# A change to a kernel

A Trainium2 kernel in Tile. Each change is traced through the code before it is run; then its result is given, and at the end why.

## The inputs

From the reference program:

~~~python
D_MODEL = 1024
BATCH = 1
SEQ = 1024
DEPTH = 1
DEC_BATCH = 8
DEC_SEQ = 4
PAST_LEN = 8192
PAGE_SIZE = 128
H_A = 4
DK_A = 128
DV_A = 128
QK_A = H_A * DK_A
VW_A = H_A * DV_A
QKV_W = 2 * QK_A + VW_A
CONV_A = 4
CHUNK_A = 64
H_B = 4
E_B = 128
DV_B = 128
HE_B = H_B * E_B
VW_B = H_B * DV_B
CHUNK_B = 32
D_FF = 2816
CONV_F = 3
EPS = 1e-6
IN_SPLITS = (QK_A, QK_A, VW_A, H_A, H_A, VW_A, HE_B, HE_B, VW_B, VW_B, D_MODEL, D_MODEL)
N_IN = sum(IN_SPLITS)
kernel_name = "gdn_hgrn2_convffn_hybrid_step"
_drawn_inputs = setup_inputs
def setup_inputs(seed: int = 0) -> dict:
    key = jax.random.key(seed)
    ks = jax.random.split(key, 24)
    f32 = jnp.float32
    def nrm(k, shape, scale):
        return jax.random.normal(k, shape, f32) * scale
    dt_init = jnp.exp(jax.random.uniform(ks[10], (DEPTH, H_A), f32, math.log(1e-3), math.log(1e-1)))
    return {
        "x_prompt": nrm(ks[0], (BATCH, SEQ, D_MODEL), 1.0),
        "x_sample": nrm(ks[1], (DEC_BATCH, DEC_SEQ, D_MODEL), 1.0),
        "cache_conv_qkv": nrm(ks[2], (DEPTH, DEC_BATCH, CONV_A - 1, QKV_W), 1.0),
        "state_delta": nrm(ks[3], (DEPTH, DEC_BATCH, H_A, DK_A, DV_A), 0.05),
        "state_hgrn": nrm(ks[4], (DEPTH, DEC_BATCH, H_B, E_B, DV_B), 0.1),
        "cache_ffn_conv": nrm(ks[5], (DEPTH, DEC_BATCH, CONV_F - 1, D_FF), 1.0),
        "g_attn": 1.0 + nrm(ks[6], (DEPTH, D_MODEL), 0.02),
        "w_in": nrm(ks[7], (DEPTH, D_MODEL, N_IN), D_MODEL ** -0.5),
        "w_conv_a": nrm(ks[8], (DEPTH, CONV_A, QKV_W), CONV_A ** -0.5),
        "a_log": jnp.log(jax.random.uniform(ks[9], (DEPTH, H_A), f32, 1.0, 16.0)),
        "dt_bias": dt_init + jnp.log(-jnp.expm1(-dt_init)),
        "g_out_a": 1.0 + nrm(ks[11], (DEPTH, DV_A), 0.02),
        "w_branch_a": nrm(ks[12], (DEPTH, VW_A, D_MODEL), VW_A ** -0.5),
        "lb_logits": nrm(ks[13], (DEPTH + 1, HE_B), 0.5),
        "g_out_b": 1.0 + nrm(ks[14], (DEPTH, DV_B), 0.02),
        "w_branch_b": nrm(ks[15], (DEPTH, VW_B, D_MODEL), VW_B ** -0.5),
        "w_out": nrm(ks[16], (DEPTH, D_MODEL, D_MODEL), D_MODEL ** -0.5),
        "g_ffn": 1.0 + nrm(ks[17], (DEPTH, D_MODEL), 0.02),
        "w_ffn_gate": nrm(ks[18], (DEPTH, D_MODEL, D_FF), D_MODEL ** -0.5),
        "w_ffn_up": nrm(ks[19], (DEPTH, D_MODEL, D_FF), D_MODEL ** -0.5),
        "w_ffn_conv": nrm(ks[20], (DEPTH, CONV_F, D_FF), CONV_F ** -0.5),
        "w_ffn_down": nrm(ks[21], (DEPTH, D_FF, D_MODEL), D_FF ** -0.5),
        "g_final": 1.0 + nrm(ks[22], (D_MODEL,), 0.02),
    }
def setup_inputs(seed=0):
    import zlib
    import numpy as np
    out = dict(_drawn_inputs(seed))
    spreads = {}
    factors = {'g_out_a': 7.301, 'g_out_b': 8.0, 'g_ffn': 2.76, 'g_final': 2.816}
    for name, (base, spread) in spreads.items():
        noise = np.random.default_rng([zlib.crc32(name.encode()), seed]).standard_normal(out[name].shape)
        drawn = base * np.exp(spread * noise) if base else spread * noise
        out[name] = __import__('jax').numpy.asarray(drawn.astype(out[name].dtype))
    for name, factor in factors.items():
        out[name] = (out[name] * factor).astype(out[name].dtype)
    return out
~~~

## The kernel

This version passes the check below. Parts that the changes do not touch are left out, as marked.

~~~python
from contextlib import ExitStack
import concourse.bass as bass
import concourse.tile as tile
from concourse import mybir
from concourse.masks import make_identity
from concourse._compat import with_exitstack
F32 = mybir.dt.float32
F32R = mybir.dt.float32r
BF16 = mybir.dt.bfloat16
U32 = mybir.dt.uint32
U8 = mybir.dt.uint8
AF = mybir.ActivationFunctionType
ALU = mybir.AluOpType
P = 128
D = 1024
KD = D // P
SEQ = 1024
NBAT = 8
STEP = 4
T = SEQ + NBAT * STEP
NT = 9
NC = 8
BW = 352
NB = 3
NG = 4
GW = 256
H = 4
FF = 2816
# ... lines 29 to 34 stand in the diff
@with_exitstack
def hybrid_step(ctx: ExitStack, tc: tile.TileContext, ins, outs):
    nc = tc.nc
    I = ins
    y_p, y_s, cq_p, dl_p, hg_p, fc_p, cq_s, dl_s, hg_s, fc_s = outs
    PSUM = bass.MemoryType.PSUM
    DRAM = bass.MemoryType.DRAM
    const = ctx.enter_context(tc.tile_pool(name="const", bufs=1))
    hbuf = ctx.enter_context(tc.tile_pool(name="hbuf", bufs=1))
    wpool = ctx.enter_context(tc.tile_pool(name="wpool", bufs=2))
    gp = ctx.enter_context(tc.tile_pool(name="gp", bufs=2))
    psd = ctx.enter_context(tc.tile_pool(name="psd", bufs=4, space=PSUM))
    psm = ctx.enter_context(tc.tile_pool(name="psm", bufs=4, space=PSUM))
    dram = ctx.enter_context(tc.tile_pool(name="dram", bufs=1, space=DRAM))
    def PSD(name="pd"):
        return psd.tile([P, 512], F32, name=name, tag="pd")
    def PSM(name="pm"):
        return psm.tile([P, 512], F32, name=name, tag="pm")
    def hslot(i, shape, dt, name):
        return hbuf.tile(shape, dt, name=name, tag=f"h{i}")
    ident = const.tile([P, P], F32, name="ident")
    make_identity(nc, ident)
    pexp = const.tile([P, 2, 9], F32, name="pexp")
    nc.gpsimd.memset(pexp[:, 0, :], -0.5)
    nc.gpsimd.memset(pexp[:, 1, :], 0.5)
    def power(out, in_, which):
        n, w = in_.shape
        nc.gpsimd.tensor_tensor(out, in_, pexp[:n, which, :w], ALU.pow)
    hhi = hslot(0, [P, KD, T], F32R, "hhi")
    hlo = hslot(1, [P, KD, T], F32R, "hlo")
# ... lines 65 to 75 stand in the diff
                w = ap.shape[-1]
                nc.sync.dma_start(out=raw[:, k0:k0 + nk, :w], in_=ap.rearrange("(k p) n -> p k n", p=P))
                k0 += nk
            split(hi[:, :k0, j * P:j * P + w], lo[:, :k0, j * P:j * P + w], raw[:, :k0, :w], eng)
        return hi, lo
    w_in = I["w_in"].rearrange("l k n -> (l k) n")
    def w_in_pair(c0, c1):
        return load_w([[(KD, w_in[:, c:c + P])] for c in (c0, c1) if c is not None])
    def mm3(ps, whi, wlo, xhi, xlo, ks):
        n = len(ks)
        for q, (kw, kx) in enumerate(ks):
            nc.tensor.matmul(ps, whi[:, kw], xhi[:, kx], start=q == 0, stop=False)
            nc.tensor.matmul(ps, whi[:, kw], xlo[:, kx], start=False, stop=False)
            nc.tensor.matmul(ps, wlo[:, kw], xhi[:, kx], start=False, stop=q == n - 1)
    NS = NBAT * STEP
# ... lines 91 to 98 left out
    def proj_cm(W, j, m, evac, src=None):
        hi, lo = W
        xhi, xlo = src or (hhi, hlo)
        for nb in range(NB):
            ps = PSD()
            bs = slice(nb * BW, (nb + 1) * BW)
            mm3(ps[:m, :BW], hi[:, :, j * P:j * P + m], lo[:, :, j * P:j * P + m], xhi[:, :, bs], xlo[:, :, bs],
                [(k, k) for k in range(KD)])
            evac(nb, ps[:m, :BW])
            yield
# ... lines 109 to 132 left out
    def norm(t, xt, g_bc, work, xn, sq=None):
        n = rows(t)
        ss = work.tile([P, 1], F32, name="ss", bufs=4)
        rs = work.tile([P, 1], F32, name="rs", bufs=4)
        nc.scalar.activation((xn if sq is None else sq)[:n], xt[:n], AF.Square, accum_out=ss[:n])
        nc.vector.tensor_scalar(ss[:n], ss[:n], 1.0 / D, EPS, op0=ALU.mult, op1=ALU.add)
        power(rs[:n], ss[:n], 0)
        nc.vector.scalar_tensor_tensor(xn[:n], xt[:n], rs[:n], g_bc[:n], ALU.mult, ALU.mult)
    def to_cm(t, xn, dst):
        n = rows(t)
        for g in range(2):
            ps = PSM()
            pv = ps.rearrange("p (k n) -> p k n", k=4)
            for k in range(4):
                nc.tensor.transpose(out=pv[:, k, :n], in_=xn[:n, (4 * g + k) * P:(4 * g + k + 1) * P],
                                    identity=ident[:n, :n])
            cs = slice(t * P, t * P + n)
            split(dst[0][:, 4 * g:4 * g + 4, cs], dst[1][:, 4 * g:4 * g + 4, cs], pv[:, :, :n])
# ... lines 151 to 161 left out
    def conv_proj(W, j, width, wT, cacheT, out_cache, dst, dst_s, zp, src=None):
        pad = width - 1
        per = pad + STEP
        zw = pad + SEQ + NBAT * per
        z = zp.tile([P, zw], F32, name="z", tag="z")
        zs = z[:, pad + SEQ:].rearrange("p (b t) -> p b t", t=per)
        nc.gpsimd.memset(z[:, 0:pad], 0.0)
        nc.gpsimd.tensor_copy(zs[:, :, 0:pad], cacheT.rearrange("p (b t) -> p b t", t=pad))
        def ev(nb, ps):
            a = nb * BW
            e = min(a + BW, SEQ)
            nc.scalar.copy(out=z[:, pad + a:pad + e], in_=ps[:, :e - a])
            if nb == NB - 1:
                nc.scalar.copy(out=zs[:, :, pad:], in_=ps[:, e - a:].rearrange("p (b t) -> p b t", t=STEP))
        for i, _ in enumerate(proj_cm(W, j, P, ev, src)):
            if i < NB - 1:
                yield
        nc.gpsimd.tensor_copy(out_cache[:, 0:pad], z[:, SEQ:SEQ + pad])
        nc.gpsimd.tensor_copy(out_cache[:, pad:].rearrange("p (b t) -> p b t", t=pad), zs[:, :, STEP:])
        cw = zw - pad
        co = zp.tile([P, cw], F32, name="co", tag="z")
        nc.vector.tensor_scalar(co, z[:, 0:cw], wT[:, 0:1], None, op0=ALU.mult)
        for q in range(1, width):
            nc.vector.scalar_tensor_tensor(co, z[:, q:q + cw], wT[:, q:q + 1], co, ALU.mult, ALU.add)
        nc.scalar.activation(dst, co[:, :SEQ], AF.Silu)
        cs = co[:, cw - NBAT * per:].rearrange("p (b t) -> p b t", t=per)[:, :, pad:]
        nc.scalar.activation(dst_s.rearrange("p (b t) -> p b t", t=STEP), cs, AF.Silu)
        yield
    def store_conv_cache(src, ntile, r, dst_p, dst_s, pool, tag):
        npad = dst_p.shape[0]
        for k0 in range(0, ntile, 4):
            k1 = min(ntile, k0 + 4)
            w = (k1 - k0) * P
            ps = PSM()
            for k in range(k0, k1):
                nc.tensor.transpose(out=ps[:r, (k - k0) * P:(k - k0 + 1) * P], in_=src[:, k, :], identity=ident)
            rowt = pool.tile([r, 4 * P], F32, name="rowt", tag=tag)
# ... lines 199 to 209 stand in the diff
        t = gp.tile([P, T], F32, name="sl")
        yield from conv_proj(W, j, 4, cwT[:, ti, 24:28], cwT[:, ti, 0:24], cout[:, ti, :], t[:, :SEQ],
                             qkv_s[:, kind, h, :], zp or mp)
        nc.scalar.dma_start(out=qkv_d[kind, h], in_=t[:, :SEQ])
        done.add(("qkv", kind, h))
    start = ExitStack()
    ini = start.enter_context(tc.tile_pool(name="init", bufs=1))
    n1 = start.enter_context(tc.tile_pool(name="n1", bufs=3))
    g_bc = ini.tile([P, D], F32, name="g_bc")
    wab = ini.tile([P, KD, 16], F32R, name="wab")
    rab = ini.tile([P, KD, 8], F32, name="rab")
    xts = {}
    def load_x(t):
        xts[t] = n1.tile([P, D], F32, name="xt", bufs=6)
# ... lines 224 to 243 left out
    def ab_block(nb):
        ps = PSD()
        bs = slice(nb * BW, (nb + 1) * BW)
# ... lines 247 to 251 left out
        nc.scalar.copy(out=abT[:, bs], in_=ps[:16, :BW])
    def rowsT(dst, src, n, r):
        for k0 in range(0, n, 512 // r):
            k1 = min(n, k0 + 512 // r)
            ps = PSM()
            for k in range(k0, k1):
                nc.tensor.transpose(out=ps[:, (k - k0) * r:(k - k0 + 1) * r], in_=src[:r, k * P:(k + 1) * P],
                                    identity=ident[:r, :r])
            nc.vector.tensor_copy(dst[:, k0:k1, :], ps[:, :(k1 - k0) * r].rearrange("p (k r) -> p k r", r=r))
    cw = ini.tile([28, 1536], F32, name="cw")
# ... lines 262 to 291 left out
    ald = const.tile([P, 2, H], F32, name="ald")
    nc.sync.dma_start(out=ald[:, 0, :], in_=I["a_log"].broadcast_to([P, H]))
    nc.sync.dma_start(out=ald[:, 1, :], in_=I["dt_bias"].broadcast_to([P, H]))
    cm1(6)
    next(first[1])
# ... lines 297 to 299 left out
    cm1(8)
    ab_block(2)
    for gen in first:
        for _ in gen:
# ... lines 304 to 310 stand in the diff
    for t in range(NT):
        n = rows(t)
        nc.tensor.transpose(out=pv[:n, t, :], in_=abT[:, t * P:t * P + n], identity=ident[:16, :16])
    nc.vector.tensor_copy(ab[:, :NC, :], pv[:, :NC, 0:8])
    nc.vector.tensor_copy(ab[:32, NC, :], pv[:32, NC, 0:8])
# ... lines 316 to 350 stand in the diff
            s = 1 << l
            nb = 64 // s
            v = lmask[:, l, :].rearrange("p (n r) -> p n r", r=s)
            nc.gpsimd.affine_select(out=v, in_=ones[:, :64].rearrange("p (n r) -> p n r", r=s),
                                    pattern=[[-2 * s, nb], [0, s]], compare_op=ALU.is_ge, fill=0.0, base=0,
                                    channel_multiplier=1)
            nc.gpsimd.affine_select(out=v, in_=v, pattern=[[2 * s, nb], [0, s]], compare_op=ALU.is_ge, fill=0.0,
# ... lines 358 to 369 stand in the diff
    nc.vector.tensor_tensor(lmx, le[:, :, 0], le[:, :, 1], ALU.add)
# ... lines 371 to 384 stand in the diff
        u, y, w, a = (uy[:, k] for k in range(4))
        nc.vector.tensor_tensor(a, ab[:, :, 0:4],
                                ald[:, 1, :].rearrange("p (o h) -> p o h", o=1).broadcast_to([P, NT, H]), ALU.add)
        nc.vector.tensor_scalar(w, a, -1.0, None, op0=ALU.mult)
# ... lines 389 to 392 left out
        nc.vector.scalar_tensor_tensor(y, u, 1.0, y, ALU.subtract, ALU.subtract)
        nc.vector.reciprocal(u, u)
        nc.vector.tensor_tensor(y, y, u, ALU.mult)
        nc.vector.tensor_tensor(w, w, y, ALU.subtract)
        nc.vector.tensor_scalar(a, a, 0.0, None, op0=ALU.max)
        nc.vector.tensor_tensor(a, a, w, ALU.add)
        nc.vector.tensor_tensor(gcol, a, nea.rearrange("p (o h) -> p o h", o=1).broadcast_to([P, NT, H]), ALU.mult)
        for h in range(H):
            hs = slice(32 * h, 32 * h + 32)
# ... lines 402 to 408 stand in the diff
        nc.tensor.matmul(ps[:, 0:32], tri, g8, start=True, stop=True)
        nc.tensor.matmul(ps[:, 32:64], ones, g8, start=True, stop=True)
        nc.tensor.matmul(ps[:, 64:96], ones, gm, start=True, stop=True)
        nc.tensor.matmul(ps[:, 96:97], eem_s[:, 1, :], gb_s[:, 0:1], start=True, stop=True)
        nc.scalar.activation(eG, ps[:, 0:32].rearrange("p (t h) -> p t h", h=H), AF.Exp)
        nc.scalar.activation(eGl, ps[:, 32:64].rearrange("p (t h) -> p t h", h=H), AF.Exp)
        nc.scalar.activation(eGl_s, ps[:, 64:96].rearrange("p (h b) -> p h b", b=NBAT), AF.Exp)
        nc.scalar.activation(eG_s[:, 0:1], ps[:, 96:97], AF.Exp)
        nc.vector.tensor_scalar(neG, eG, -1.0, None, op0=ALU.mult)
        nc.vector.tensor_scalar(eG_s[:, 1:2], eG_s[:, 0:1], -1.0, None, op0=ALU.mult)
        yield
    mixp = ctx.enter_context(ExitStack())
    mp = mixp.enter_context(tc.tile_pool(name="mix", bufs=2))
# ... lines 422 to 432 left out
    def act_work(W, j, func, dst, dst_s, key, post=None):
        t = gp.tile([P, T], F32, name="sl")
        def ev(nb, ps):
            a = nb * BW
            e = min(a + BW, SEQ)
            nc.scalar.activation(t[:, a:e], ps[:, :e - a], func)
            if nb == NB - 1:
                nc.scalar.activation(dst_s, ps[:, e - a:], func)
# ... lines 441 to 450 left out
    def f_work(W, j, h):
        def post(t):
# ... lines 453 to 458 left out
    def ib_work():
        for q in range(2):
            hi, lo = w_in_pair(OFF_IB + q * 256, OFF_IB + q * 256 + P)
# ... lines 462 to 489 left out
    def pair(c0, c1, f0, f1):
        W = w_in_pair(c0, c1)
# ... lines 492 to 496 left out
    def head_post(x, o_sb, ss, eps_t, og, ps_cols):
# ... lines 498 to 508 left out
        for p0 in range(0, npair, 4):
            p1 = min(p0 + 4, npair)
            ps = PSM()
            pv = ps[:, :(p1 - p0) * n].rearrange("p (k t) -> p k t", t=n)
# ... lines 513 to 522 left out
        ps = PSM()
        pv = ps[:, :nk * P].rearrange("p (a h b t) -> p a h b t", a=nk, h=H, t=STEP)
# ... lines 525 to 533 left out
        ps = PSM()
# ... lines 535 to 538 left out
        ks = mp.tile([P, 2, P], F32R, name="ksp", tag="sT", bufs=1)
        ks = [ks[:, 0, :], ks[:, 1, :]]
# ... lines 541 to 568 left out
        c0 = 2 * g
# ... lines 570 to 623 left out
        X = os_tile([P, 8, 32], "X")
# ... lines 625 to 705 left out
                t1 = mp.tile([P, H, P], F32, name="t1", bufs=1)
# ... lines 707 to 747 left out
        ps = PSM()
# ... lines 749 to 762 left out
        ps = PSM()
# ... lines 764 to 780 left out
        ps = PSM()
# ... lines 782 to 784 left out
        ps = PSM()
# ... lines 786 to 789 left out
        ps = PSM()
# ... lines 791 to 793 left out
        ps = yield from sample_products(I["state_delta"], qkv_s[:, 0:2], 2)
        yield 0.3
        yv, t1, ut = mp.tile([P, P], F32, name="yv_s", tag="U2_s", bufs=1), T1("t1_s"), T1("ut_s")
# ... lines 797 to 816 left out
        nc.scalar.activation(kk, f, AF.Copy, bias=1.0, scale=-1.0)
# ... lines 818 to 876 left out
    def hgrn_group(g, St, attn):
# ... lines 878 to 897 left out
        for cc in range(2):
# ... lines 899 to 901 left out
            for h in range(H):
                hs = slice(h * P, (h + 1) * P)
                ch = 2 * h + cc
# ... lines 905 to 926 left out
    def hgrn_sample():
# ... lines 928 to 937 left out
        ps = PSM()
        nc.tensor.transpose(out=ps[:, 0:P], in_=kk, identity=ident)
        nc.scalar.copy(out=kgt, in_=ps[:, 0:P])
        ps = yield from sample_products(I["state_hgrn"], qf_s[:, 0:1], 1)
        yield 0.3
        t1 = T1("t1h", "t1_s")
        nc.scalar.copy(out=t1, in_=ps[:, 0:P])
# ... lines 945 to 963 left out
    for _ in decay_beta():
        for _ in range(4):
# ... lines 966 to 978 left out
    def drive(gen, rate=1.0, every=2):
        i = 0
        while True:
# ... lines 982 to 986 left out
            if side and i % every == 0:
                if next(side[0], None) is None:
                    side.pop(0)
    St = None
    side.append(gdn_sample())
    for g in range(NG):
        St = drive(gdn_group(g, St))
    store_conv_cache(cout, 12, 27, cq_p[0, 0], cq_s.rearrange("l b t c -> (l b t) c"), mp, "z")
    side.append(hgrn_sample())
    attn = mp.tile([P, 8, P], F32, name="attn", tag="kvt", bufs=1)
    nc.gpsimd.memset(attn, 0.0)
    St = None
    for g in range(NG):
        St = drive(hgrn_group(g, St, attn))
# ... lines 1001 to 1011 stand in the diff
            fill.step()
            fill.step()
        nc.sync.dma_start(out=raw[:, x * H:(x + 1) * H, a:b], in_=oT_d[x][:, :, a:b].rearrange("h p t -> p h t"))
# ... lines 1015 to 1026 stand in the diff
    rp = rpx.enter_context(tc.tile_pool(name="res", bufs=3))
# ... lines 1028 to 1064 stand in the diff
                res = rp.tile([P, 2, 256], F32, name="res")
# ... lines 1066 to 1072 stand in the diff
                mm_s(ps[:, :256], ms, hi, lo, [(k, k) for k in range(KD)])
# ... lines 1074 to 1139 stand in the diff
            for q in range(2):
                qs = slice(q * 512, (q + 1) * 512)
# ... lines 1142 to 1170 stand in the diff
_OUTS = [(1, 1024, 1024), (8, 4, 1024), (1, 1, 3, 1536), (1, 1, 4, 128, 128), (1, 1, 4, 128, 128), (1, 1, 2, 2816),
         (1, 8, 3, 1536), (1, 8, 4, 128, 128), (1, 8, 4, 128, 128), (1, 8, 2, 2816)]
def kernel(**inputs):
    import numpy as np
# ... lines 1175 to 1178 left out
    for name in _INS:
        a = np.ascontiguousarray(inputs[name])
        arrays[f"in_{name}"] = a
        ins[name] = nc.dram_tensor(f"in_{name}", a.shape, mybir.dt.from_np(a.dtype), kind="ExternalInput").ap()
    for i, shape in enumerate(_OUTS):
        outs.append(nc.dram_tensor(f"out_{i}", shape, F32, kind="ExternalOutput").ap())
# ... lines 1185 to 1188 left out
~~~

## The check

Each version is built for the chip and then run in the instruction-level simulator with its race detector on. The run must end, and the outputs must be finite and agree with the reference within bounds. A version can fail by a data race, a semaphore race, a deadlock, NaN or inf, wrong values, a read of memory that it has not written, or a refusal by the build. The simulator fills memory that was never written with NaN and refuses most reads of bytes that still belong to an earlier tile. Tile gives a tile its slot at its first write; tiles of one tag take their slots in the order in which the code first writes them, while other ready work may be reordered; a deadlock over slots is found when the kernel is built. The race detector takes semaphore waits and drains, with what follows from them, as order. Queue order serves between TensorE's matmuls and transposes, except in the row-tile case below; on another engine it does not order a compute instruction's write after an earlier compute instruction's read, whatever the distance. It also counts as data races, when nothing orders them, two engines on one PSUM bank and 32-partition quadrant, reads included; two matmuls from different row tiles of one tiling mode into one bank and quadrant; and two Pool instructions in which different Q7 cores both read or both write the same 16 partitions, the cores being counted from each operand's start partition. A wait on an engine's compute instruction covers its earlier compute instructions. Most reads of SBUF or PSUM bytes last written under another tensor's name are refused, padding included.

## Change 1, to the kernel above

~~~diff
--- before.py
+++ after.py
@@ -29,6 +29,9 @@
 NFF = FF // P
 EPS = 1e-6
 OFF_Q, OFF_K, OFF_V, OFF_AB, OFF_OGA = 0, 512, 1024, 1536, 1544
+QT = [(0, 256), (256, 512), (512, 784), (784, T)]
+MID = 512
+QW = 272
 OFF_QB, OFF_FB, OFF_IB, OFF_OGB, OFF_GA, OFF_GB = 2056, 2568, 3080, 3592, 4104, 5128
 def rows(t):
     return P if t < NC else NBAT * STEP
@@ -65,11 +68,15 @@
     def split(hi, lo, src, eng=None):
         nc.scalar.copy(out=hi, in_=src)
         (eng or nc.vector).tensor_tensor(lo, src, hi.bitcast(F32), ALU.subtract)
+    def w8(name):
+        return wpool.tile([P, KD, 256], F32R, name=name, tag="w8", bufs=5)
+    def wraw():
+        return wpool.tile([P, KD, P], F32, name="wraw", bufs=4)
     def load_w(parts, eng=None):
-        hi = wpool.tile([P, KD, 256], F32R, name="whi")
-        lo = wpool.tile([P, KD, 256], F32R, name="wlo")
+        hi = w8("whi")
+        lo = w8("wlo")
         for j, half in enumerate(parts):
-            raw = wpool.tile([P, KD, P], F32, name="wraw")
+            raw = wraw()
             k0 = 0
             w = 0
             for nk, ap in half:
@@ -199,11 +206,13 @@
             nc.scalar.copy(out=rowt[:, :w], in_=ps[:r, :w])
             nc.scalar.dma_start(out=dst_p[:, k0 * P:k1 * P], in_=rowt[0:npad, :w])
             nc.scalar.dma_start(out=dst_s[:, k0 * P:k1 * P], in_=rowt[npad:, :w])
-    cwT = const.tile([P, 12, 28], F32, name="cwT")
+    mixc_x = ExitStack()
+    mixc = mixc_x.enter_context(tc.tile_pool(name="mixc", bufs=1))
+    cwT = mixc.tile([P, 12, 28], F32, name="cwT")
     fwT = const.tile([P, NFF, 19], F32, name="fwT")
     lbT = const.tile([P, H, 2], F32, name="lbT")
-    cout = const.tile([P, 12, 27], F32, name="cout")
-    qkv_s = const.tile([P, 3, H, 32], F32, name="qkv_s")
+    cout = mixc.tile([P, 12, 27], F32, name="cout")
+    qkv_s = mixc.tile([P, 3, H, 32], F32, name="qkv_s")
     done = set()
     def qkv_work(W, j, kind, h, zp=None):
         ti = (4, 0, 8)[kind] + h
@@ -304,7 +313,7 @@
             pass
     rowsT(fwT, fw, NFF, 19)
     rowsT(lbT, lr, H, 2)
-    ab = const.tile([P, NT, 8], F32, name="ab")
+    ab = mixc.tile([P, NT, 8], F32, name="ab")
     nc.gpsimd.memset(ab[:, NC, :], 0.0)
     ps = PSM()
     pv = ps[:, :NT * 16].rearrange("p (t c) -> p t c", c=16)
@@ -316,35 +325,35 @@
     nc.vector.tensor_tensor(ab[:, :NC, :], ab[:, :NC, :], pv[:, :NC, 8:16], ALU.add)
     nc.vector.tensor_tensor(ab[:32, NC, :], ab[:32, NC, :], pv[:32, NC, 8:16], ALU.add)
     start.close()
-    ones = const.tile([P, P], F32, name="ones")
+    ones = mixc.tile([P, P], F32, name="ones")
     nc.gpsimd.memset(ones, 1.0)
-    eem = const.tile([P, 2, P], F32, name="eem")
+    eem = mixc.tile([P, 2, P], F32, name="eem")
     for k in range(2):
         nc.gpsimd.affine_select(out=eem[:, k, :], in_=ones, pattern=[[1, P]], compare_op=ALU.is_ge, fill=0.0,
                                 base=k - 1, channel_multiplier=-1)
     tri = eem[:, 1, :]
-    slow = const.tile([P, P], F32, name="slow")
+    slow = mixc.tile([P, P], F32, name="slow")
     nc.gpsimd.affine_select(out=slow, in_=ones, pattern=[[-1, P]], compare_op=ALU.is_ge, fill=0.0,
                             base=-1, channel_multiplier=1)
     NBLK = P // STEP
-    bm = const.tile([P, NBLK, STEP], F32, name="bm")
+    bm = mixc.tile([P, NBLK, STEP], F32, name="bm")
     nc.gpsimd.affine_select(out=bm, in_=ones.rearrange("p (b t) -> p b t", t=STEP), pattern=[[-STEP, NBLK], [0, STEP]],
                             compare_op=ALU.is_ge, fill=0.0, base=0, channel_multiplier=1)
     nc.gpsimd.affine_select(out=bm, in_=bm, pattern=[[STEP, NBLK], [0, STEP]], compare_op=ALU.is_ge,
                             fill=0.0, base=STEP - 1, channel_multiplier=-1)
     bmf = bm.rearrange("p b t -> p (b t)")
-    m96 = const.tile([96, NBAT], F32, name="m96")
+    m96 = mixc.tile([96, NBAT], F32, name="m96")
     for i in range(3):
         nc.gpsimd.tensor_copy(m96[32 * i:32 * i + 32, :], bm[32 * i:32 * i + 32, NBAT * i:NBAT * (i + 1), 0])
-    eem_s = const.tile([P, 2, P], F32, name="eem_s")
+    eem_s = mixc.tile([P, 2, P], F32, name="eem_s")
     for k in range(2):
         nc.gpsimd.tensor_tensor(eem_s[:, k, :], eem[:, k, :], bmf, ALU.mult)
-    slow_s = const.tile([P, P], F32, name="slow_s")
+    slow_s = mixc.tile([P, P], F32, name="slow_s")
     nc.gpsimd.tensor_tensor(slow_s, slow, bmf, ALU.mult)
-    last_s = const.tile([P, NBLK, STEP], F32, name="last_s")
+    last_s = mixc.tile([P, NBLK, STEP], F32, name="last_s")
     nc.gpsimd.memset(last_s, 0.0)
     nc.gpsimd.tensor_copy(last_s[:, :, STEP - 1], bm[:, :, STEP - 1])
-    lmask_u = const.tile([P, 5, 64], U8, name="lmask_u")
+    lmask_u = mixc.tile([P, 5, 64], U8, name="lmask_u")
     with tc.tile_pool(name="lm", bufs=1) as lmp:
         lmask = lmp.tile([P, 5, 64], F32, name="lmask")
         for l in range(5):
@@ -358,12 +367,12 @@
                                     base=s - 1, channel_multiplier=-1)
         nc.gpsimd.tensor_copy(lmask_u, lmask)
     ident_u = ident.bitcast(U32)
-    nea = const.tile([P, H], F32, name="nea")
+    nea = mixc.tile([P, H], F32, name="nea")
     nc.scalar.activation(nea, ald[:, 0, :], AF.Exp)
     nc.vector.tensor_scalar(nea, nea, -1.0, None, op0=ALU.mult)
-    lb = const.tile([P, 2, H], F32, name="lb")
-    lmx = const.tile([P, H], F32, name="lmx")
-    le = const.tile([P, H, 2], F32, name="le")
+    lb = mixc.tile([P, 2, H], F32, name="lb")
+    lmx = mixc.tile([P, H], F32, name="lmx")
+    le = mixc.tile([P, H, 2], F32, name="le")
     nc.vector.tensor_tensor(lmx, lbT[:, :, 0], lbT[:, :, 1], ALU.max)
     nc.vector.tensor_tensor(le, lbT, lmx.rearrange("p (h o) -> p h o", o=1).broadcast_to([P, H, 2]), ALU.subtract)
     nc.scalar.activation(le, le, AF.Exp)
@@ -371,14 +380,14 @@
     nc.vector.reciprocal(lmx, lmx)
     nc.vector.tensor_tensor(lb[:, 0, :], le[:, :, 0], lmx, ALU.mult)
     nc.vector.tensor_scalar(lb[:, 1, :], lb[:, 0, :], -1.0, 1.0, op0=ALU.mult, op1=ALU.add)
-    gcol = const.tile([P, NT, H], F32, name="gcol")
-    beta = const.tile([P, NT, H], F32, name="beta")
-    eG = const.tile([P, NC, H], F32, name="eG")
-    neG = const.tile([P, NC, H], F32, name="neG")
-    eGl = const.tile([P, NC, H], F32, name="eGl")
-    eGl_s = const.tile([P, H, NBAT], F32, name="eGl_s")
-    gb_s = const.tile([P, 2], F32, name="gb_s")
-    eG_s = const.tile([P, 2], F32, name="eG_s")
+    gcol = mixc.tile([P, NT, H], F32, name="gcol")
+    beta = mixc.tile([P, NT, H], F32, name="beta")
+    eG = mixc.tile([P, NC, H], F32, name="eG")
+    neG = mixc.tile([P, NC, H], F32, name="neG")
+    eGl = mixc.tile([P, NC, H], F32, name="eGl")
+    eGl_s = mixc.tile([P, H, NBAT], F32, name="eGl_s")
+    gb_s = mixc.tile([P, 2], F32, name="gb_s")
+    eG_s = mixc.tile([P, 2], F32, name="eG_s")
     def decay_beta():
         nc.scalar.activation(beta, ab[:, :, 4:8], AF.Sigmoid)
         uy = mp.tile([P, 4, NT, H], F32, name="uy", tag="z")
@@ -402,7 +411,7 @@
             nc.scalar.dma_start(out=gb_s[hs, 0:1], in_=gcol[:32, NC, h:h + 1])
             nc.scalar.dma_start(out=gb_s[hs, 1:2], in_=beta[:32, NC, h:h + 1])
         yield
-        gm = const.tile([P, NBLK], F32, name="gm")
+        gm = mixc.tile([P, NBLK], F32, name="gm")
         nc.vector.tensor_scalar(gm, bm[:, :, 0], gb_s[:, 0:1], None, op0=ALU.mult)
         ps = PSM()
         g8 = gcol[:, :NC, :].rearrange("p t h -> p (t h)")
@@ -1001,11 +1010,14 @@
     for gen in side:
         drive(gen)
     mixp.close()
+    mixc_x.close()
+    x1_d = dram.tile([T, D], F32, name="x1_d")
+    act_d = dram.tile([NFF, P, T], F32, name="act_d")
     post = ctx.enter_context(tc.tile_pool(name="post", bufs=1))
-    mhi = post.tile([P, KD, T], F32R, name="mhi", tag="m0")
+    mA = post.tile([P, 2, KD, 2 * QW], F32R, name="mA", tag="mA")
     x1s = post.tile([32, D], F32, name="x1s")
     nc.sync.dma_start(out=x1s, in_=x_rows(NC))
-    raw = post.tile([P, 2 * H, T], F32, name="raw", tag="m1")
+    raw = post.tile([P, 2 * H, T], F32, name="raw", tag="mB")
     last = (NG - 1) * GW
     for x, a, b in ((0, 0, T), (1, 0, last), (1, last, T)):
         if a:
@@ -1015,12 +1027,14 @@
     fill.drain()
     ohi = hslot(0, [P, 2 * H, T], F32R, "ohi")
     olo = hslot(1, [P, 2 * H, T], F32R, "olo")
-    for nb in range(NB):
-        bs = slice(nb * BW, (nb + 1) * BW)
-        w = 2 if nb else 1
+    for i, (b0, b1) in enumerate(QT):
+        bs = slice(b0, b1)
+        w = 2 if i else 1
         for h in range(0, 2 * H, w):
             split(ohi[:, h:h + w, bs], olo[:, h:h + w, bs], raw[:, h:h + w, bs])
-    mlo = post.tile([P, KD, T], F32R, name="mlo", tag="m1")
+    mB = post.tile([P, 2, KD, 2 * QW], F32R, name="mB", tag="mB")
+    def mcols(part, ks, t0, t1):
+        return mA[:, part, ks, t0:t1] if t1 <= MID else mB[:, part, ks, t0 - MID:t1 - MID]
     wba = I["w_branch_a"].rearrange("l k n -> (l k) n")
     wbb = I["w_branch_b"].rearrange("l k n -> (l k) n")
     rpx = ExitStack()
@@ -1028,37 +1042,153 @@
     with tc.tile_pool(name="br", bufs=1) as bp:
         for d0 in range(0, KD, 2):
             hi, lo = load_w([[(H, wba[:, d * P:(d + 1) * P]), (H, wbb[:, d * P:(d + 1) * P])] for d in (d0, d0 + 1)])
-            for nb in range(NB):
-                bs = slice(nb * BW, (nb + 1) * BW)
+            ds = slice(d0, d0 + 2)
+            for b0, b1 in QT:
+                bs = slice(b0, b1)
+                n = b1 - b0
                 sga = gp.tile([P, T], F32, name="sga", tag="sl")
-                sgb = bp.tile([P, 2, BW], F32, name="sgb")
-                sgs = (sga[:, :2 * BW].rearrange("p (d t) -> p d t", t=BW), sgb)
+                sgb = bp.tile([P, 2, QW], F32, name="sgb")
+                sgs = (sga[:, :2 * n].rearrange("p (d t) -> p d t", t=n), sgb[:, :, :n])
                 for x in range(2):
                     nc.sync.dma_start(out=sgs[x], in_=sg_d[x][d0:d0 + 2, :, bs].rearrange("d p t -> p d t"))
                 for x in range(2):
                     for j in range(2):
                         js = slice(j * P, (j + 1) * P)
                         ps = PSD()
-                        mm3(ps[:, :BW], hi[:, :, js], lo[:, :, js], ohi[:, :, bs], olo[:, :, bs],
+                        mm3(ps[:, :n], hi[:, :, js], lo[:, :, js], ohi[:, :, bs], olo[:, :, bs],
                             [(x * H + k, x * H + k) for k in range(H)])
-                        nc.vector.tensor_tensor(sgs[x][:, j], ps[:, :BW], sgs[x][:, j], ALU.mult)
-                nc.vector.tensor_tensor(sgs[0], sgs[0], sgb, ALU.add)
-                split(mhi[:, d0:d0 + 2, bs], mlo[:, d0:d0 + 2, bs], sgs[0])
-    x1 = hslot(0, [P, NC, D], F32, "x1")
-    tmp = hslot(1, [P, 8, D], F32, "tmp")
-    g2 = tmp[:, 0, :]
-    nc.scalar.dma_start(out=g2, in_=I["g_ffn"].broadcast_to([P, D]))
+                        nc.vector.tensor_tensor(sgs[x][:, j], ps[:, :n], sgs[x][:, j], ALU.mult)
+                nc.vector.tensor_tensor(sgs[0], sgs[0], sgs[1], ALU.add)
+                split(mcols(0, ds, b0, b1), mcols(1, ds, b0, b1), sgs[0])
+    HK = KD // 2
+    def wino_weights(w, f0):
+        r0, r1 = wraw(), wraw()
+        for r, f in ((r0, f0), (r1, f0 + 1)):
+            nc.sync.dma_start(out=r, in_=w[:, f * P:(f + 1) * P].rearrange("(k p) n -> p k n", p=P))
+        out = []
+        def group(src, n):
+            t = w8("wg").rearrange("p a b -> p (a b)").rearrange("p (s k n) -> p s k n", s=2, n=P)
+            split(t[:, 0, :n], t[:, 1, :n], src)
+            out.append(t)
+        a11, a12, a21, a22 = r0[:, :HK], r0[:, HK:], r1[:, :HK], r1[:, HK:]
+        def pair_tile(name):
+            t = gp.tile([P, T], F32, name=name, tag="sl")
+            return t[:, :KD * P].rearrange("p (k n) -> p k n", n=P)
+        yield out
+        s12 = pair_tile("s12")
+        nc.gpsimd.tensor_tensor(s12[:, HK:], a21, a22, ALU.add)
+        nc.gpsimd.tensor_tensor(s12[:, :HK], s12[:, HK:], a11, ALU.subtract)
+        group(r0, KD)
+        yield
+        s34 = pair_tile("s34")
+        nc.gpsimd.tensor_tensor(s34[:, :HK], a11, a21, ALU.subtract)
+        nc.gpsimd.tensor_tensor(s34[:, HK:], a12, s12[:, :HK], ALU.subtract)
+        group(s12, KD)
+        yield
+        group(s34, KD)
+        yield
+        group(a22, HK)
+        yield
+    WOF = ((0, 0), (1, 0), (1, HK), (2, 0), (0, HK), (2, HK), (3, 0))
+    def wino(W, X, n, gt, steps, c11, c12, c21, c22):
+        banks = [PSD(f"x{i}") for i in range(4)]
+        x1, x6, x5, x7 = (b[:, :n] for b in banks)
+        def mm(i, ps, start):
+            g, k0 = WOF[i]
+            hi, lo = X[i]
+            for k in range(HK):
+                w = W[g][:, :, k0 + k]
+                nc.tensor.matmul(ps, w[:, 0], hi[:, k], start=start and k == 0, stop=False, skip_group_check=True)
+                nc.tensor.matmul(ps, w[:, 0], lo[:, k], start=False, stop=False, skip_group_check=True)
+                nc.tensor.matmul(ps, w[:, 1], hi[:, k], start=False, stop=k == HK - 1, skip_group_check=True)
+        def tmp(name):
+            return gt.tile([P, QW], F32, name=name)[:, :n]
+        mm(0, x1, True)
+        m1 = tmp("m1")
+        nc.scalar.copy(out=m1, in_=x1)
+        mm(1, x6, True)
+        u2 = tmp("u2")
+        nc.vector.tensor_tensor(u2, m1, x6, ALU.add)
+        next(steps, None)
+        mm(2, x5, True)
+        m5 = tmp("m5")
+        nc.scalar.copy(out=m5, in_=x5)
+        mm(3, x7, True)
+        u3 = tmp("u3")
+        nc.vector.tensor_tensor(u3, u2, x7, ALU.add)
+        c22(u3, m5)
+        mm(4, x1, False)
+        c11(x1)
+        next(steps, None)
+        mm(5, x5, False)
+        c12(u2, x5)
+        next(steps, None)
+        mm(6, x7, False)
+        c21(u2, x7)
+        next(steps, None)
+    F0 = hslot(0, [P, KD * T], F32, "F0")
+    x1 = F0[:, :NC * D].rearrange("p (t d) -> p t d", d=D)
+    hT = hslot(1, [P, KD * T], F32, "hT")
+    hA = hT[:, :KD * MID].rearrange("p (k t) -> p k t", k=KD)
+    hB = hT[:, KD * MID:].rearrange("p (k t) -> p k t", k=KD)
     def x1t(t):
         return x1[:, t, :] if t < NC else x1s
     msp = rpx.enter_context(tc.tile_pool(name="msp", bufs=1))
+    g2 = msp.tile([P, D], F32, name="g2")
+    nc.scalar.dma_start(out=g2, in_=I["g_ffn"].broadcast_to([P, D]))
     ms = msp.tile([P, KD, 2 * NS], F32R, name="ms")
-    nc.scalar.copy(out=ms[:, :, 0:NS], in_=mhi[:, :, SEQ:].bitcast(F32))
-    nc.scalar.copy(out=ms[:, :, NS:], in_=mlo[:, :, SEQ:].bitcast(F32))
+    nc.scalar.copy(out=ms[:, :, 0:NS], in_=mB[:, 0, :, MID:].bitcast(F32))
+    nc.scalar.copy(out=ms[:, :, NS:], in_=mB[:, 1, :, MID:].bitcast(F32))
     w_out = I["w_out"].rearrange("l k n -> (l k) n")
     xr = I["x_prompt"].rearrange("b (t p) d -> p (b t) d", p=P)
+    wg = I["w_ffn_gate"].rearrange("l k n -> (l k) n")
+    wu = I["w_ffn_up"].rearrange("l k n -> (l k) n")
+    wd = I["w_ffn_down"].rearrange("l k n -> (l k) n")
+    def norm2(t):
+        n = rows(t)
+        sq = gp.tile([P, T], F32, name="sq", tag="sl")[:, :D]
+        xt = x1t(t)
+        nc.scalar.dma_start(out=x1_d[t * P:t * P + n, :], in_=xt[:n])
+        norm(t, xt, g2, const, xt, sq)
+    def to_raw(t):
+        n = rows(t)
+        dst, c0 = (hA, t * P) if t * P < MID else (hB, t * P - MID)
+        for g in range(2):
+            ps = PSM()
+            pv = ps.rearrange("p (k n) -> p k n", k=4)
+            for k in range(4):
+                nc.tensor.transpose(out=pv[:, k, :n], in_=x1t(t)[:n, (4 * g + k) * P:(4 * g + k + 1) * P],
+                                    identity=ident[:n, :n])
+            nc.scalar.copy(out=dst[:, 4 * g:4 * g + 4, c0:c0 + n], in_=pv[:, :, :n])
+    def wino_acts(src, n, tb, ops):
+        b11, b12, b21, b22 = (src[:, k:k + HK, c:c + n] for k in (0, HK) for c in (0, n))
+        t1, t2, t4 = (tb[:, i * HK * n:(i + 1) * HK * n].rearrange("p (k t) -> p k t", t=n) for i in range(3))
+        split(*ops[0], b11)
+        nc.vector.tensor_tensor(t1, b12, b11, ALU.subtract)
+        nc.vector.tensor_tensor(t2, b22, t1, ALU.subtract)
+        yield
+        split(*ops[1], t2)
+        nc.gpsimd.tensor_tensor(b12, b22, b12, ALU.subtract)
+        yield
+        split(*ops[2], t1)
+        nc.gpsimd.tensor_tensor(t4, b21, t2, ALU.subtract)
+        yield
+        split(*ops[3], b12)
+        yield
+        split(*ops[4], b21)
+        yield
+        split(*ops[5], b22)
+        yield
+        split(*ops[6], t4)
+        yield
+    def first_weights():
+        g = wino_weights(wg, 0)
+        return next(g), g
     for q in range(4):
         hi, lo = load_w([[(KD, w_out[:, c:c + P])] for c in (q * 256, q * 256 + P)])
         qs = slice(q * 256, (q + 1) * 256)
+        if q == 3:
+            Wn, gen_n = first_weights()
         for t in range(NT):
             n = rows(t)
             if t % 2 == 0 and t < NC:
@@ -1066,7 +1196,8 @@
                 nc.sync.dma_start(out=res, in_=xr[:, t:t + 2, qs])
             ps = PSD()
             if t < NC:
-                mm3(ps[:, :256], mhi[:, :, t * P:t * P + n], mlo[:, :, t * P:t * P + n], hi, lo,
+                ks = slice(0, KD)
+                mm3(ps[:, :256], mcols(0, ks, t * P, t * P + n), mcols(1, ks, t * P, t * P + n), hi, lo,
                     [(k, k) for k in range(KD)])
                 nc.vector.tensor_tensor(x1[:, t, qs], res[:, t % 2], ps[:, :256], ALU.add)
             else:
@@ -1074,66 +1205,187 @@
                 for r in range(2):
                     nc.vector.tensor_tensor(x1s[:, qs], x1s[:, qs], ps[r * NS:(r + 1) * NS, :256], ALU.add)
             if q == 3:
-                norm(t, x1t(t), g2, const, tmp[:, 1 + t % 6, :])
-                if t >= 3:
-                    to_cm(t - 3, tmp[:, 1 + (t - 3) % 6, :], (mhi, mlo))
+                norm2(t)
+                if 3 <= t < 7:
+                    to_raw(t - 3)
+                if t in (4, 5):
+                    next(gen_n)
+                if t == 6:
+                    o1 = post.tile([P, 2, KD, 2 * QW], F32R, name="o1", tag="mA")
+                    o1 = o1.rearrange("p a k t -> p (a k t)").rearrange("p (i s k t) -> p i s k t", i=4, s=2, k=HK)
+                    opsA = [(o1[:, i, 0, :, :256], o1[:, i, 1, :, :256]) for i in range(4)]
+                    opsA += [None] * 3
+                    genA = wino_acts(hA, 256, hT[:, KD * MID:], opsA)
+                    for _ in range(2):
+                        next(genA)
+    for _ in range(2):
+        next(genA)
+    o2 = post.tile([P, 2, KD, 2 * QW], F32R, name="o2", tag="mB")
+    o2 = o2.rearrange("p a k t -> p (a k t)").rearrange("p (i s k t) -> p i s k t", i=4, s=2, k=HK)
+    for i in range(3):
+        opsA[4 + i] = (o2[:, i, 0, :, :256], o2[:, i, 1, :, :256])
+    opsB = [((o1 if i < 4 else o2)[:, i % 4, 0, :, :], (o1 if i < 4 else o2)[:, i % 4, 1, :, :]) for i in range(7)]
     rpx.close()
-    wg = I["w_ffn_gate"].rearrange("l k n -> (l k) n")
-    wu = I["w_ffn_up"].rearrange("l k n -> (l k) n")
-    wd = I["w_ffn_down"].rearrange("l k n -> (l k) n")
-    fp = ctx.enter_context(tc.tile_pool(name="ff", bufs=2))
-    fout = fp.tile([P, NFF, 18], F32, name="fout", bufs=1)
+    fpx = ExitStack()
+    fp = fpx.enter_context(tc.tile_pool(name="ff", bufs=1, reuse_waits="tile"))
+    gt = fpx.enter_context(tc.tile_pool(name="gt", bufs=2, reuse_waits="tile"))
+    fout = fp.tile([P, NFF, 18], F32, name="fout")
+    zc = fp.tile([P, NFF, 2], F32, name="zc")
+    ZW = 2 + MID + NBAT * 6
     NCH = NFF // 2
-    last = {}
+    def room(o, n):
+        return F0[:, o:o + n]
+    zb = [room(i * 2 * ZW, 2 * ZW).rearrange("p (f t) -> p f t", f=2) for i in range(2)]
+    co = room(4 * ZW, 2 * ZW).rearrange("p (f t) -> p f t", f=2)
+    gab = [room(6 * ZW + i * 4 * QW, 2 * 2 * QW).rearrange("p (f t) -> p f t", f=2) for i in range(2)]
+    HB = 2 * 2 * QW
+    gab = [room(6 * ZW + i * HB, HB).rearrange("p (f t) -> p f t", f=2) for i in range(2)]
+    ab_ = [room(6 * ZW + (2 + i) * HB, HB).rearrange("p (f t) -> p f t", f=2) for i in range(2)]
+    def gate(f0, half, X, W, steps, ga, z):
+        n = (256, QW)[half]
+        w = 2 * n
+        ns = 0 if half == 0 else NS
+        np_ = n - ns
+        zs = z[:, :, 2 + MID:].rearrange("p f (b t) -> p f b t", t=6)
+        if half == 0:
+            nc.gpsimd.memset(z[:, :, 0:2], 0.0)
+        else:
+            nc.gpsimd.tensor_copy(z[:, :, 0:2], zc[:, f0:f0 + 2, :])
+            for f in range(2):
+                nc.gpsimd.tensor_copy(zs[:, f, :, 0:2], fwT[:, f0 + f, 0:16].rearrange("p (b t) -> p b t", t=2))
+        def q2(f, op):
+            op(z[:, f, 2 + n:2 + n + np_], slice(0, np_), None)
+            if ns:
+                op(zs[:, f, :, 2:], slice(np_, n), STEP)
+        def cut(a, c, t):
+            a = a[:, c]
+            return a if t is None else a.rearrange("p (b t) -> p b t", t=t)
+        wino(W, X, n, gt, steps,
+             lambda x: nc.scalar.copy(out=z[:, 0, 2:2 + n], in_=x),
+             lambda u, x: q2(0, lambda o, c, t: nc.vector.tensor_tensor(o, cut(u, c, t), cut(x, c, t), ALU.add)),
+             lambda u, x: nc.vector.tensor_tensor(z[:, 1, 2:2 + n], u, x, ALU.add),
+             lambda u, m: q2(1, lambda o, c, t: nc.gpsimd.tensor_tensor(o, cut(u, c, t), cut(m, c, t), ALU.add)))
+        if half == 0:
+            nc.gpsimd.tensor_copy(zc[:, f0:f0 + 2, :], z[:, :, MID:MID + 2])
+        else:
+            nc.gpsimd.tensor_copy(fout[:, f0:f0 + 2, 0:2], z[:, :, MID:MID + 2])
+            for f in range(2):
+                nc.gpsimd.tensor_copy(fout[:, f0 + f, 2:].rearrange("p (b t) -> p b t", t=2), zs[:, f, :, STEP:])
+        cw = MID if half == 0 else ZW - 2
+        for f in range(2):
+            wT = fwT[:, f0 + f, 16:19]
+            nc.scalar.activation(co[:, f, :cw], z[:, f, 0:cw], AF.Copy, scale=wT[:, 0:1])
+            for q in (1, 2):
+                nc.vector.scalar_tensor_tensor(co[:, f, :cw], z[:, f, q:q + cw], wT[:, q:q + 1], co[:, f, :cw],
+                                               ALU.mult, ALU.add)
+        nc.scalar.activation(ga[:, :, :MID], co[:, :, :MID], AF.Silu)
+        if ns:
+            for f in range(2):
+                cs = co[:, f, MID:cw].rearrange("p (b t) -> p b t", t=6)[:, :, 2:]
+                nc.scalar.activation(ga[:, f, MID:].rearrange("p (b t) -> p b t", t=STEP), cs, AF.Silu)
+    def up(f0, half, X, W, steps, ga, a):
+        n = (256, QW)[half]
+        w = 2 * n
+        t0 = half * MID
+        wino(W, X, n, gt, steps,
+             lambda x: nc.vector.tensor_tensor(a[:, 0, :n], x, ga[:, 0, :n], ALU.mult),
+             lambda u, x: nc.vector.tensor_tensor(a[:, 0, n:w], u, x, ALU.add),
+             lambda u, x: nc.vector.tensor_tensor(a[:, 1, :n], u, x, ALU.add),
+             lambda u, m: nc.gpsimd.tensor_tensor(a[:, 1, n:w], u, m, ALU.add))
+        nc.vector.tensor_tensor(a[:, 0, n:w], a[:, 0, n:w], ga[:, 0, n:w], ALU.mult)
+        nc.vector.tensor_tensor(a[:, 1, :w], a[:, 1, :w], ga[:, 1, :w], ALU.mult)
+        nc.scalar.dma_start(out=act_d[f0:f0 + 2, :, t0:t0 + w].rearrange("f p t -> p f t"), in_=a[:, :, :w])
+    todo = [(half, f0, k) for half in range(2) for f0 in range(0, NFF, 2) for k in range(2)]
+    for _ in gen_n:
+        pass
+    queue = []
+    def fetch(i):
+        if i < len(todo):
+            g = wino_weights((wg, wu)[todo[i][2]], todo[i][1])
+            queue.append((next(g), g))
+    fetch(1)
+    W = Wn
+    late = []
+    for i, (half, f0, k) in enumerate(todo):
+        fetch(i + 2)
+        Wnext, gn = queue.pop(0) if queue else (None, iter(()))
+        if i == 0:
+            def mixed(gn):
+                for _ in range(2):
+                    next(genA)
+                next(gn)
+                yield
+                next(genA)
+                next(gn)
+                yield
+                next(gn)
+                yield
+                next(gn)
+                yield
+            gn = mixed(gn)
+        elif i == 1:
+            def mixed1(gn):
+                for t in (4, 5, 6, 7, 8):
+                    to_raw(t)
+                    if t < 8:
+                        next(gn)
+                        yield
+            gn = mixed1(gn)
+        elif half == 0 and i == NCH * 2 - 1:
+            genB = wino_acts(hB, QW, hT[:, :KD * MID], opsB)
+            def mixedB(gn):
+                next(gn)
+                yield
+                next(genB)
+                next(genB)
+                next(gn)
+                yield
+                next(genB)
+                next(gn)
+                yield
+                next(genB)
+                next(gn)
+                yield
+            gn = mixedB(gn)
+        X = opsA if half == 0 else opsB
+        n2 = (i // 2) % 2
+        if k == 0:
+            gate(f0, half, X, W, gn, gab[n2], zb[n2])
+        else:
+            up(f0, half, X, W, gn, gab[n2], ab_[n2])
+        if half == 0 and i == NCH * 2 - 1:
+            for _ in genB:
+                pass
+        W = Wnext
+    store_conv_cache(fout, NFF, 18, fc_p[0, 0], fc_s.rearrange("l b t c -> (l b t) c"), gt, "rowt")
+    fpx.close()
+    fp = ctx.enter_context(tc.tile_pool(name="ffd", bufs=2, reuse_waits="tile"))
+    acc = hslot(0, [P, KD * T], F32, "acc")
+    x1 = acc[:, :NC * D].rearrange("p (t d) -> p t d", d=D)
+    act = hslot(1, [P, 8 * T], F32R, "act")
+    ahi = act[:, :4 * (T + NS)].rearrange("p (k t) -> p k t", k=4)
+    alo = act[:, 4 * (T + NS):].rearrange("p (k t) -> p k t", k=4)
+    fin = {}
     def load_down(f0):
-        hi = wpool.tile([P, KD, 256], F32R, name="whi")
-        lo = wpool.tile([P, KD, 256], F32R, name="wlo")
+        hi = w8("whi")
+        lo = w8("wlo")
         hv = hi.rearrange("p a b -> p (a b)").rearrange("p (k n) -> p k n", n=D)
         lv = lo.rearrange("p a b -> p (a b)").rearrange("p (k n) -> p k n", n=D)
         for k in range(2):
-            raw = wpool.tile([P, KD, P], F32, name="wraw")
-            rv = raw.rearrange("p a b -> p (a b)")
+            rv = wraw().rearrange("p a b -> p (a b)")
             nc.sync.dma_start(out=rv, in_=wd[(f0 + k) * P:(f0 + k + 1) * P, :])
             split(hv[:, k, :], lv[:, k, :], rv)
         return hv, lv
-    def gate_up(ch):
-        f0 = 2 * ch
-        Wg = load_w([[(KD, wg[:, f * P:(f + 1) * P])] for f in (f0, f0 + 1)])
-        ga = [gp.tile([P, T], F32, name="ga", tag="sl") for _ in range(2)]
-        gens = [conv_proj(Wg, j, 3, fwT[:, f0 + j, 16:19], fwT[:, f0 + j, 0:16], fout[:, f0 + j, :], ga[j][:, :SEQ],
-                          ga[j][:, SEQ:], fp, (mhi, mlo)) for j in range(2)]
-        if ch == 0:
-            next(gens[0])
-            next(gens[0])
-            for t in range(NT - 3, NT):
-                to_cm(t, tmp[:, 1 + t % 6, :], (mhi, mlo))
-        for gen in gens:
-            for _ in gen:
-                pass
-        if ch == 0:
-            act = hslot(1, [P, 8 * T], F32R, "act")
-            last["act"] = (act[:, :4 * (T + NS)].rearrange("p (k t) -> p k t", k=4),
-                           act[:, 4 * (T + NS):].rearrange("p (k t) -> p k t", k=4))
-        ahi, alo = last["act"]
-        Wu = load_w([[(KD, wu[:, f * P:(f + 1) * P])] for f in (f0, f0 + 1)])
+    def load_act(ch):
         s0 = 2 * (ch % 2)
-        for j in range(2):
-            a = ga[j]
-            def ev(nb, ps):
-                bs = slice(nb * BW, (nb + 1) * BW)
-                nc.vector.tensor_tensor(a[:, bs], ps, a[:, bs], ALU.mult)
-                e = min(bs.stop, SEQ)
-                nc.scalar.copy(out=ahi[:, s0 + j, bs], in_=a[:, bs])
-                nc.vector.tensor_tensor(alo[:, s0 + j, bs.start:e], a[:, bs.start:e],
-                                        ahi[:, s0 + j, bs.start:e].bitcast(F32), ALU.subtract)
-                if nb == NB - 1:
-                    nc.vector.tensor_tensor(ahi[:, s0 + j, T:], a[:, e:], ahi[:, s0 + j, e:T].bitcast(F32), ALU.subtract)
-            for _ in proj_cm(Wu, j, P, ev, (mhi, mlo)):
-                pass
-    def down(ch):
-        ahi, alo = last["act"]
+        r = fp.tile([P, 2, T], F32, name="ra")
+        nc.sync.dma_start(out=r, in_=act_d[2 * ch:2 * ch + 2].rearrange("f p t -> p f t"))
+        nc.scalar.copy(out=ahi[:, s0:s0 + 2, :T], in_=r)
+        hv = ahi[:, s0:s0 + 2].bitcast(F32)
+        nc.vector.tensor_tensor(alo[:, s0:s0 + 2, :SEQ], r[:, :, :SEQ], hv[:, :, :SEQ], ALU.subtract)
+        nc.vector.tensor_tensor(ahi[:, s0:s0 + 2, T:], r[:, :, SEQ:], hv[:, :, SEQ:T], ALU.subtract)
+    def down(ch, dh, dl):
         s0 = 2 * (ch % 2)
-        dh, dl = load_down(2 * ch)
         for t in [NC] + list(range(NC)):
             n = rows(t)
             ts = slice(t * P, t * P + n)
@@ -1142,29 +1394,40 @@
                 ps = PSD()
                 if t < NC:
                     mm3(ps, ahi[:, s0:s0 + 2, ts], alo[:, s0:s0 + 2, ts], dh[:, :, qs], dl[:, :, qs], [(0, 0), (1, 1)])
-                    nc.vector.tensor_tensor(x1[:, t, qs], x1[:, t, qs], ps, ALU.add)
+                    if ch:
+                        nc.vector.tensor_tensor(x1[:, t, qs], x1[:, t, qs], ps, ALU.add)
+                    else:
+                        nc.scalar.copy(out=x1[:, t, qs], in_=ps)
                 else:
                     mm_s(ps, ahi[:, s0:s0 + 2, SEQ:], dh[:, :, qs], dl[:, :, qs], [(0, 0), (1, 1)])
                     for r in range(2):
                         nc.vector.tensor_tensor(x1s[:, qs], x1s[:, qs], ps[r * NS:(r + 1) * NS], ALU.add)
+            if 1 <= ch <= 4 and t < NC and t // 2 == ch - 1:
+                nc.gpsimd.tensor_tensor(x1[:, t, :], x1[:, t, :], x1r[:, t, :D], ALU.add)
             if ch == NCH - 1:
-                yt = last["y"][:, t, :D] if t < NC else gp.tile([P, T], F32, name="yts", tag="sl")[:, :D]
-                norm(t, x1t(t), last["g"], const, yt, last["sq"][:, t % NC, :D])
+                yt = fin["y"][:, t, :D] if t < NC else gp.tile([P, T], F32, name="yts", tag="sl")[:, :D]
+                norm(t, x1t2(t), fin["g"], const, yt, fin["sq"][:, t % 4, :D])
                 dst = y_p.rearrange("b s d -> (b s) d")[t * P:(t + 1) * P, :] if t < NC else \
                     y_s.rearrange("b s d -> (b s) d")
                 nc.sync.dma_start(out=dst, in_=yt[:n])
-    gate_up(0)
+    def x1t2(t):
+        return x1[:, t, :] if t < NC else x1s
+    nc.sync.dma_start(out=x1s, in_=x1_d[SEQ:, :])
+    x1r = post.tile([P, KD, 2 * 2 * QW], F32, name="x1r", tag="mA")
+    nc.sync.dma_start(out=x1r[:, :, :D], in_=x1_d[:SEQ, :].rearrange("(t p) d -> p t d", p=P))
+    fin["sq"] = post.tile([P, KD, 2 * 2 * QW], F32, name="sq", tag="mB")
+    fin["g"] = fin["sq"][:, 4, :D]
+    nc.scalar.dma_start(out=fin["g"], in_=I["g_final"].rearrange("(o d) -> o d", o=1).broadcast_to([P, D]))
+    Wd = load_down(0)
+    load_act(0)
     for ch in range(NCH):
         if ch + 1 < NCH:
-            gate_up(ch + 1)
+            Wn = load_down(2 * ch + 2)
+            load_act(ch + 1)
         else:
-            store_conv_cache(fout, NFF, 18, fc_p[0, 0], fc_s.rearrange("l b t c -> (l b t) c"), fp, "z")
-            g_bc = fp.tile([P, D], F32, name="g_bc3", tag="z")
-            nc.scalar.dma_start(out=g_bc, in_=I["g_final"].rearrange("(o d) -> o d", o=1).broadcast_to([P, D]))
-            last["g"] = g_bc
-            last["y"] = post.tile([P, KD, T], F32, name="y", tag="m0")
-            last["sq"] = post.tile([P, KD, T], F32, name="sq", tag="m1")
-        down(ch)
+            fin["y"] = post.tile([P, KD, 2 * 2 * QW], F32, name="y", tag="mA")
+        down(ch, *Wd)
+        Wd = Wn
 _INS = ["x_prompt", "x_sample", "cache_conv_qkv", "state_delta", "state_hgrn", "cache_ffn_conv", "g_attn", "w_in",
         "w_conv_a", "a_log", "dt_bias", "g_out_a", "w_branch_a", "lb_logits", "g_out_b", "w_branch_b", "w_out",
         "g_ffn", "w_ffn_gate", "w_ffn_up", "w_ffn_conv", "w_ffn_down", "g_final"]
~~~

### Trace

1. The diff, in order.
- Constants `QT`, `MID` = 512, `QW` = 272.
- `wpool` gets tag "w8" (bufs=5) and "wraw" (bufs=4).
- Mix-only constants move to pool `mixc`, closed after `mixp`.
- `x1_d` and `act_d` are new in DRAM.
- `mhi`/`mlo` become `mA`/`mB`, split by token at 512.
- `wino_weights`, `wino` and `wino_acts` are added: Winograd products in four "pd" banks.
- `hslot(0)` becomes `F0`, holding `x1`; `hslot(1)` becomes `hT`, viewed as `hA` and `hB`.
- `norm2` saves x1 to DRAM and normalises in place; `to_raw` transposes into `hA`/`hB`.
- `gate`/`up` place `zb`, `co`, `gab`, `ab_` inside `F0`.
- The `todo` loop comes next, and then the down phase with `acc`, `x1r`, `fin`.

2. Pool nesting. `mixc` opens before `start`; `start`, `mixp` and then `mixc_x` close. `rpx` closes before `fpx` opens, and `fpx` before "ffd". The order is last in, first out. "w8" takes 5·8192 = 40960 bytes against 32768 before; "wraw" takes 16384 against 8192. The mix phase therefore grows by 16 KiB, and the total cannot be formed because the mix tiles are left out.

3. `mcols`. For (784, 1056) the columns of `mB` are 272..544, and its width is 544. The token tiles t=0..3 end at 512 or below and use `mA`; t=4..7 use `mB`; `ms` reads `mB` at 512..544. At t=6 `mA` has no reader left, so `o1` can take tag "mA". `o2` follows the last `mB` read. Both fit.

4. Is the algebra right? WOF pairs a11·b11, s2·t2, s1·t1, s3·t3, a12·b21, s4·b22, a22·t4. Here s2 = a21+a22−a11, s4 = a12−s2, t2 = b22−b12+b11, t3 = b22−b12, t4 = b21−t2. c11 = P1+P2; c12 = u2+P5+P3; c21 = u2+P7+P4; c22 = u3+P5. These are the Winograd identities with the sign of t4 absorbed.

5. PSUM. `mm(4, x1, False)` accumulates after `m1` was copied out. The Trainium skill's PSUM page says a matmul without `first_mm` adds where the bit is set, that VectorE and ScalarE accesses leave the bits alone, and that a synchronised read mid-group is allowed. Each of the four banks has one open group, so no other `first_mm` clears it.

6. Slots of "w8". A `wino` holds four groups; step 1 takes the fifth slot. Step 2 comes after `mm(4)`, when g1 (last read by `mm(2)`) and g0 are finished; step 3 follows `mm(5)` and frees g2. At q==3, `hi` and `lo` plus two groups make four. "wraw" holds two tiles for i+1 and two for i+2, exactly four. In "sl", `s12` and `s34` are live together in two slots; at t=5 the slot of `sq` is already free for `s34`. No cycle appears.

7. Operand generation. At i=0 four yields of `genA` are done (ops 0..3). Step 1 makes ops 4 and 5 after `mm(1)`, before `mm(4)`; step 2 makes op 6 before `mm(6)`. `genA` uses `hT[:, 4096:]` for t1, t2, t4: 3·4·256 = 3072 of 4352 columns, the region of `hB`. That explains why `to_raw(4..8)` waits until i=1.

8. Does x1 still hold tiles 4..7 at i=1? `norm2` leaves the normalised rows in `x1 = F0[:, :NC * D]`, so tile t sits at F0 columns 1024t..1024t+1024. The DRAM copy in `x1_d` is taken before normalising, and `to_raw` reads `x1t(t)` from F0.

9. Room in F0. ZW = 2+512+48 = 562. `zb[0]` is 0..1124, `zb[1]` 1124..2248, `co` 2248..3372. HB = 1088, so after the second assignment `gab[0]` is 3372..4460, `gab[1]` 4460..5548, `ab_[0]` 5548..6636, `ab_[1]` 6636..7724. All end below 8448.

10. First trip, i=0: `gate(0, 0, opsA, ..., gab[0], zb[0])`. `z` and `co` cover tiles 0..3, already transposed in the q==3 loop at t=3..6. Then `nc.scalar.activation(ga[:, :, :MID], co[:, :, :MID], AF.Silu)` writes f=0 at 3372..3884 and f=1 at 3916..4428. Tile 4 starts at 4096, so its features 0..331 are replaced by silu output.

11. Is tile 4 read before that? `if 3 <= t < 7: to_raw(t - 3)` covers only 0..3. `mixed1` does `to_raw(4)` at the first `next(steps, None)` of i=1, after the whole of `gate` in the code. Tile follows that order as a read after a write, so the transpose faithfully takes the overwritten bytes.

12. Second trip, i=1: `up` writes `ab_[0]`. After step 1, `c22` writes a[:,1,256:512], i.e. 5548+544+256 = 6348..6604, inside tile 6 (6144..7168). `c11` writes a[:,0,:256] at 5548..5804, inside tile 5 (5120..6144), before step 2 runs `to_raw(5)`. Tile 6 is read in step 3 and is overwritten too. Tile 7 starts at 7168 and survives to the fifth pass, which the final `next(steps)` and yields allow: `to_raw(7)` falls in step 4.

13. Does `to_raw(8)` run? Four `next` calls reach the yield after t=7 and stop; t=8 needs a fifth. `wino` contains four `next(steps, None)` calls: after `u2`, after `c11`, after `c12`, after `c21`. Nothing drains `gn` afterwards. So `hB` columns 512..544 (the sample tokens) would never get their transposes.

14. What lies there then? `wino_acts(hB, QW, ...)` reads b12 and b22 at columns 272..544. `hB[k, 512:544]` sits at offset 544k+512 in the tail of `hT`, whose earlier contents are t1, t2, t4 at offsets 0..3072. Offsets for k=0..4 (512, 1056, 1600, 2144, 2688) were written as scratch under the name `hT`; k=5..7 start at 3232, 3776 and 4320, beyond 3072, and no printed line writes them in `hT`. These bytes last belonged to `olo`, whose tile is 8·1056 columns and covers them.

15. Recheck the loop of step 13: the generator body on resumption after the yield of t=3rd item continues with the next t. Calls 1..4 perform t=4,5,6,7, each ending in a yield. t=8 would follow a fifth call only, and `up` makes none. The finding stands.

16. Later parts. `genB` begins at i=43 by `split(*ops[0], b11)`, then `b12 - b11` reads columns 272..544 for k=0..3 (scratch, finite) and `b22 - t1` reads k=4..7, including offsets 3232..3264. That is a read of bytes in `hT` still written under `olo`, which the check refuses.

17. Weighing. The overwrites in steps 10 and 12 give finite wrong values, seen only when outputs are compared. The missing `to_raw(8)` leads to a read of bytes never written by `hT` during the run, on every schedule, and it stops the run before any comparison. The forecast is a refused read of another tile's data at `genB`, with wrong values behind it.

Verdict before the run: it reads memory that it has not written, or goes out of bounds (chance of passing: 3 in 100).

### Result

The version read memory that it had not written, or went out of bounds.

~~~text
RuntimeError: Attempt to read data for sbuf tensor hT_9116 (id: 594) accessed memory that's potentially conflicting with
  - olo_8010 (line 57, id: 543)
~~~

## Trying a fix

Steps 13 to 16 found this fault: `hT_9116` is the tensor that `genB` reads, and `olo_8010` owns the bytes that the missing `to_raw(8)` never wrote. Steps 10 to 12 hold too, so all transposes must precede `gate`; moving the scratch of `genA` into dead `F0` tiles frees `hB`.

~~~diff
--- before.py
+++ after.py
@@ -1216,5 +1216,5 @@
                     opsA = [(o1[:, i, 0, :, :256], o1[:, i, 1, :, :256]) for i in range(4)]
                     opsA += [None] * 3
-                    genA = wino_acts(hA, 256, hT[:, KD * MID:], opsA)
+                    genA = wino_acts(hA, 256, F0[:, :KD * MID], opsA)
                     for _ in range(2):
                         next(genA)
@@ -1226,4 +1226,6 @@
         opsA[4 + i] = (o2[:, i, 0, :, :256], o2[:, i, 1, :, :256])
     opsB = [((o1 if i < 4 else o2)[:, i % 4, 0, :, :], (o1 if i < 4 else o2)[:, i % 4, 1, :, :]) for i in range(7)]
+    for t in range(4, NT):
+        to_raw(t)
     rpx.close()
     fpx = ExitStack()
@@ -1324,12 +1326,4 @@
                 yield
             gn = mixed(gn)
-        elif i == 1:
-            def mixed1(gn):
-                for t in (4, 5, 6, 7, 8):
-                    to_raw(t)
-                    if t < 8:
-                        next(gn)
-                        yield
-            gn = mixed1(gn)
         elif half == 0 and i == NCH * 2 - 1:
             genB = wino_acts(hB, QW, hT[:, :KD * MID], opsB)
~~~

All nine tiles are transposed before `F0` is reused, so `hB` is complete for `genB`. The new risk is the scratch in columns 0 to 3071: t1 and t2 are dead before the loop, and t4 at 2048 to 3071 is read before `co` is written, clear of `zb[0]`. No tile is added. A later fault in the down phase could still show, though none was found in the printed lines. Chance of passing: 85 in 100.

The patched version passed the check.

The run confirms the patch; the patched version was not run on a chip. It cures both faults, giving up the transposes' place among the products of i=1; `to_raw(4)` and `to_raw(5)` could run in the q==3 loop. Steps 10, 11 decide the second fault. "must precede `gate`" is too strong: before its silu suffices. "before `F0` is reused" is false: `genA`'s scratch reuses it at t=6.

## Why change 1 failed

Both faults fall under the check. It refuses most reads of bytes still belonging to an earlier tile, `genB`'s read here among them, and it compares values with the reference. For the second fault, Tile keeps the program order of a write and a later read of the same bytes, so a transpose placed after the silu gets its output. Before the change, plain loops ran `to_cm` for every tile, and `tmp` held their rows apart from `x1`. A chip would be harmed: by the code, the sample tokens would use leftover data (not run).

The trace in hindsight. The forecast was right, by the true cause. Step 13 decided it, by counting four `next(steps, None)` calls against five tiles; steps 14 and 16 carried it to `olo`.

Step 12 is false in "survives to the fifth pass": `to_raw(7)` runs on the fourth resumption, as the same sentence then says. Step 16 is false in "`genB` begins at i=43": NFF = 22, NCH = 11, so NCH * 2 - 1 = 21.

The second fault recounts correctly from the code: silu output over 4096..4428 of tile 4, and `ab_[0]` over parts of tiles 5 and 6 before their transposes. The failing run does not show it. The patched version lacks it, since all transposes precede the silu of i=0. Step 2 left the space total open; the build reached simulation, which settles that.

To carry over. When work is handed to a generator stepped from inside another routine, count the resumptions that routine makes against the items before each yield, and check that any remainder is drained. When a buffer is reused as scratch, check that every late read of its old contents comes before the first new write to the same bytes.
